# A change to a kernel

A Trainium2 kernel in Tile. Each change is traced through the code before it is run; then its result is given, and at the end why.

## The inputs

From the reference program:

~~~python
D_MODEL = 1024
BATCH = 1
SEQ = 256
DEPTH = 4
DEC_BATCH = 8
DEC_SEQ = 4
PAST_LEN = 2048
PAGE_SIZE = 128
N_MIXERS = 3
N_RET = (DEPTH + 2) // 3
N_SSD = (DEPTH + 1) // 3
N_GDN = DEPTH // 3
RET_HEADS = 4
RET_DK = D_MODEL // RET_HEADS
RET_DV = 2 * RET_DK
RET_QK = RET_HEADS * RET_DK
RET_V = RET_HEADS * RET_DV
RET_IN = 2 * RET_QK + 2 * RET_V
ROPE_BASE = 10000.0
SSD_INNER = 2 * D_MODEL
SSD_HEADDIM = 64
SSD_HEADS = SSD_INNER // SSD_HEADDIM
SSD_GROUPS = 8
SSD_STATE = 128
SSD_CONV_DIM = SSD_INNER + 2 * SSD_GROUPS * SSD_STATE
SSD_IN = SSD_INNER + SSD_CONV_DIM + SSD_HEADS
SSD_NORM_GROUP = SSD_INNER // SSD_GROUPS
GDN_KH = 8
GDN_VH = 16
GDN_DK = 128
GDN_DV = 128
GDN_KD = GDN_KH * GDN_DK
GDN_V = GDN_VH * GDN_DV
GDN_CONV_DIM = 2 * GDN_KD + GDN_V
GDN_IN = GDN_CONV_DIM + GDN_V + 2 * GDN_VH
CONV_W = 4
D_FF = 4 * D_MODEL
CHUNK = 64
RMS_EPS = 1e-6
kernel_name = "hybrid_retention_ssd_gdn_decoder_step"
~~~

The reference program's inputs, by name, type and shape:

~~~text
x_prompt: float32 [1, 256, 1024]
x_sample: float32 [8, 4, 1024]
state_ret: float32 [2, 8, 4, 256, 512]
state_ssd: float32 [1, 8, 32, 64, 128]
state_ssd_conv: float32 [1, 8, 3, 4096]
state_gdn: float32 [1, 8, 16, 128, 128]
state_gdn_conv: float32 [1, 8, 3, 4096]
norm_mix: float32 [4, 1024]
norm_mlp: float32 [4, 1024]
norm_final: float32 [1024]
ret_w_in: float32 [2, 1024, 6144]
ret_w_out: float32 [2, 2048, 1024]
ssd_w_in: float32 [1, 1024, 6176]
ssd_conv_w: float32 [1, 4, 4096]
ssd_conv_b: float32 [1, 4096]
ssd_dt_bias: float32 [1, 32]
ssd_a_log: float32 [1, 32]
ssd_d: float32 [1, 32]
ssd_norm: float32 [1, 2048]
ssd_w_out: float32 [1, 2048, 1024]
gdn_w_in: float32 [1, 1024, 6176]
gdn_conv_w: float32 [1, 4, 4096]
gdn_dt_bias: float32 [1, 16]
gdn_a_log: float32 [1, 16]
gdn_norm: float32 [1, 128]
gdn_w_out: float32 [1, 2048, 1024]
mlp_w_up: float32 [4, 1024, 4096]
mlp_w_down: float32 [4, 4096, 1024]
~~~

## The kernel

This version passes the check below. Parts that the changes do not touch are left out, as marked.

~~~python
import itertools
import numpy as np
from contextlib import ExitStack, nullcontext
import concourse.bass as bass
import concourse.tile as tile
from concourse import mybir
F32 = mybir.dt.float32
F32R = mybir.dt.float32r
I32 = mybir.dt.int32
AF = mybir.ActivationFunctionType
ALU = mybir.AluOpType
PSUM = bass.MemoryType.PSUM
D = 1024
SEQ = 256
DB, DS = 8, 4
NS = DB * DS
T = SEQ + NS
# ... lines 18 to 25 left out
RET_H, SSD_H, GDN_H = 4, 32, 16
# ... lines 27 to 29 left out
def make_consts():
# ... lines 31 to 42 left out
    dm = np.zeros((RET_H, 128, 416))
# ... lines 44 to 47 left out
        same = (ub[:, None] == ub[None, :]) & (ut[None, :] >= ut[:, None])
# ... lines 49 to 65 left out
    sel = np.zeros((128, 2))
# ... lines 67 to 85 left out
    s4 = sj & (jx[:, None] == jx[None, :])
# ... lines 87 to 93 left out
    lms = [s4 & (jt[:, None] // (2 * n) == jt[None, :] // (2 * n)) & ((jt // n % 2)[:, None] == 1) & ((jt // n % 2)[None, :] == 0)
           for n in (1, 2)]
    c["gdn_lms"] = np.stack(lms, axis=1).astype(f)
    same = jx[:, None] == ub[None, :]
    c["gdn_m4"] = np.stack([same & (jt[:, None] <= ut[None, :]), same & (ut[None, :] < jt[:, None])], axis=1).astype(f)
    u1 = np.zeros((128, 2, 128), f)
# ... lines 100 to 104 left out
def run(gen):
    for _ in gen:
        pass
class K:
    def __init__(self, ctx, tc, I, O, C, layers):
        self.tc, self.nc, self.I, self.O, self.C = tc, tc.nc, I, O, C
# ... lines 111 to 114 left out
        E = ctx.enter_context
        self.const = E(tc.tile_pool(name="const", bufs=1))
        self.xp = E(tc.tile_pool(name="xp", bufs=1))
        self.raw = E(tc.tile_pool(name="raw", bufs=2))
        self.wsp = E(tc.tile_pool(name="wsp", bufs=4))
# ... lines 120 to 123 left out
        def cload(name, shape=None, src=None):
            a = I[name] if src is None else src
            t = self.const.tile(list(a.shape) if shape is None else shape, F32, name="c_" + name)
            nc.sync.dma_start(t, a)
            return t
# ... lines 129 to 136 left out
        nc, I = self.nc, self.I
# ... lines 138 to 144 left out
        ps = self.ps("pv")
# ... lines 146 to 152 left out
    def ps(self, name, tag="m"):
        return self.psm.tile([128, 512], F32, name=name, tag=tag, bufs=2 if tag == "s" else 3)
# ... lines 155 to 158 left out
    def dense(self, xh, xl, w, evac, pre=None):
        nc, tc = self.nc, self.tc
        n, kt = w.shape[1], len(xh)
        cw = 2048 // kt
        sw = 1024 // kt
        for c0 in range(0, n, cw):
            cn = min(cw, n - c0)
            if pre is None:
                raw = self.raw.tile([128, kt, cn], F32, name="raw", tag="raw")
                with self.tc.high_priority(HP):
                    step = cn if self.started or c0 else sw
                    for s0 in range(0, cn, step):
                        nc.sync.dma_start(raw[:, :, s0:s0 + step],
                                          w[:, c0 + s0:c0 + s0 + step].rearrange("(k p) n -> p k n", p=128))
            else:
                raw = pre
            for s0 in range(0, cn, sw):
                sn = min(sw, cn - s0)
                hs, ls = [], []
                for kh in range(0, kt, kt // 2):
                    wh = self.wsp.tile([128, kt // 2, sn], F32R, name="wh", tag="wh")
                    wl = self.wsp.tile([128, kt // 2, sn], F32R, name="wl", tag="wl")
                    src = raw[:, kh:kh + kt // 2, s0:s0 + sn]
                    with self.tc.high_priority(HP):
                        nc.scalar.copy(wh, src)
                        first = self.hold.pop(0) if self.hold else None
                        with tc.issue_after(first.ins) if first else nullcontext():
                            nc.vector.tensor_tensor(out=wl, in0=src, in1=wh, op=ALU.subtract)
                    hs += [wh[:, k] for k in range(kt // 2)]
                    ls += [wl[:, k] for k in range(kt // 2)]
                for o in range(0, sn, 128):
                    os = slice(o, min(o + 128, sn))
                    self.ahead -= 1
                    if 0 <= self.ahead < 2:
                        ps = self.ps("psd", "s")[:, 0:T]
                    else:
                        ps = self.psd.tile([128, T], F32, name="psd", tag="d")
                    po = ps[:os.stop - o]
                    for k in range(kt):
                        nc.tensor.matmul(po, lhsT=hs[k][:, os], rhs=xh[k], start=(k == 0), stop=False)
                        nc.tensor.matmul(po, lhsT=hs[k][:, os], rhs=xl[k], start=False, stop=False)
                        self.last_mm = nc.tensor.matmul(po, lhsT=ls[k][:, os], rhs=xh[k], start=False,
                                                        stop=(k == kt - 1))
                    evac((c0 + s0 + o) // 128, ps)
                    yield kt * 3 * 0.124
# ... lines 204 to 223 left out
    def split(self, src, hi, lo):
        nc = self.nc
        nc.scalar.copy(hi, src)
        nc.vector.tensor_tensor(out=lo, in0=src, in1=hi, op=ALU.subtract)
    def rsqrt(self, ms, rows=slice(0, 128)):
        n = ms.shape[1]
        y = self.tmp.tile([128, 10], F32, name="rs_y", tag="rs_y", bufs=4)[:, 0:n]
        self.nc.gpsimd.tensor_tensor(out=y[rows], in0=ms[rows], in1=self.mhalf[rows].broadcast_to([rows.stop - rows.start, n]),
                                     op=ALU.pow)
        return y
    def norm_apply(self, rb):
        nc, nx = self.nc, self.nx
        for k in range(KT):
# ... lines 237 to 239 left out
            h = self.xp.tile([128, T], F32R, name=f"xh{k}", tag=f"xh{k}")
            l = self.xp.tile([128, T], F32R, name=f"xl{k}", tag=f"xl{k}")
            nc.scalar.activation(h, t, AF.Copy, scale=g)
# ... lines 243 to 247 left out
    def norm_add(self, k):
# ... lines 249 to 252 left out
        if k == KT - 1:
            sq = self.tf288("sq")
            nc.scalar.activation(sq, x, AF.Square)
            nc.vector.tensor_tensor(out=acc, in0=acc, in1=sq, op=ALU.add)
        if nx["g0"] < 64:
            h = self.xp.tile([128, T], F32R, name=f"xh{k}", tag=f"xh{k}")
            l = self.xp.tile([128, T], F32R, name=f"xl{k}", tag=f"xl{k}")
            nc.scalar.activation(h, x, AF.Copy, scale=g)
# ... lines 261 to 263 left out
        else:
            h = self.xp.tile([128, T], F32, name=f"xg{k}", tag=f"xh{k}")
            l = None
            if k < KT - 1:
                nc.scalar.activation(h, x, AF.Copy, scale=g)
            else:
                nc.vector.tensor_scalar(out=h, in0=x, scalar1=g, scalar2=None, op0=ALU.mult)
        nx["h"].append(h)
        nx["l"].append(l)
# ... lines 273 to 275 left out
        elif k < KT - 1:
            sq = self.tf288("sq")
            nc.scalar.activation(sq, x, AF.Square)
            nc.gpsimd.tensor_tensor(out=acc, in0=acc, in1=sq, op=ALU.add)
    def tok_rstd(self, acc, n, eps=EPS):
        nc = self.nc
        m = 3 * len(acc)
        ps = self.ps("ps_st", "s")
# ... lines 284 to 288 left out
        nc.vector.tensor_scalar(out=ms, in0=ps[:, 0:m], scalar1=1.0 / n, scalar2=eps, op0=ALU.mult, op1=ALU.add)
        return self.rsqrt(ms)
    def bcast(self, r, c):
        nc = self.nc
        ps = self.ps("ps_bc", "s")
        for g, (lo, hi) in enumerate(((0, 128), (128, 256), (256, 288))):
            rhs = self.ident if g < 2 else self.ident[:, 96:128]
            nc.tensor.matmul(ps[:, lo:hi], lhsT=r[:, 3 * c + g:3 * c + g + 1].broadcast_to([128, 128]), rhs=rhs,
                             start=True, stop=True)
        return ps
    def norm_finish(self):
        nc = self.nc
        r = self.tok_rstd([self.nx["acc"]], D)
        ps = self.bcast(r, 0)
        rb = self.xp.tile([128, T], F32, name="rb", tag="rb", bufs=2)
        nc.scalar.copy(rb, ps[:, 0:T])
        return rb
    def mixer(self, li):
        kind, j, i = self.layers[li]
        ctx = ExitStack()
        gen = (self.retention, self.ssd, self.gdn)[kind](ctx, j, i)
        next(gen)
        return ctx, gen
# ... lines 312 to 317 stand in the diff
            with tc.high_priority(1000):
                for h in range(2):
                    hs = slice(h * D // 2, (h + 1) * D // 2)
                    nc.sync.dma_start(xt[:, :, hs], I["x_prompt"][0].rearrange("(a p) d -> p a d", p=128)[:, :, hs])
                v = self.t128("norm_tok")[:32]
# ... lines 323 to 325 left out
                ps = self.ps("pv")
# ... lines 327 to 329 left out
            for k in range(KT):
                ps = self.ps("ps_x")
                ks = slice(k * 128, (k + 1) * 128)
# ... lines 333 to 339 left out
        next(cur[1])
        next(cur[1])
        for li in range(len(self.layers)):
            ctx, gen = cur
            run(gen)
# ... lines 345 to 350 left out
            with tc.tile_pool(name=f"mlp{i}", bufs=2) as mp:
                self.mlp(mp, i, 64 if last else self.layers[li + 1][2] * 8, None if last else cur[1])
        r = self.tok_rstd([self.nx["acc"]], D)
        with tc.tile_pool(name="fin", bufs=1) as fp:
# ... lines 355 to 357 left out
            for hlf in range(2):
                hs = slice(hlf * 512, (hlf + 1) * 512)
                for g, (lo, n) in enumerate(((0, 128), (128, 128), (256, 32))):
# ... lines 361 to 371 left out
                    else:
                        nc.scalar.activation(y[:n, g, hs], ps[:n, 0:512], AF.Copy, scale=sc[:n])
                nc.sync.dma_start(O["y_prompt"][0].rearrange("(a p) d -> p a d", p=128)[:, :, hs], y[:, 0:2, hs])
            for t in range(DS):
                nc.scalar.dma_start(O["y_sample"][:, t, :], y[t * DB:(t + 1) * DB, 2])
    def act_tiles(self):
        h = [self.actp.tile([128, T], F32R, name=f"ah{k}", tag=f"ah{k}") for k in range(KT)]
        l = [self.actp.tile([128, T], F32R, name=f"al{k}", tag=f"al{k}") for k in range(KT)]
        return h, l
    def add_out(self, k, ps):
        self.nc.vector.tensor_tensor(out=self.x[k], in0=self.x[k], in1=ps, op=ALU.add)
    def mlp(self, mp, i, nxt, consts):
        nc, I = self.nc, self.I
# ... lines 385 to 390 stand in the diff
                v = mp.tile([128, T], F32, name="v", tag="v")
                a = mp.tile([128, T], F32, name="a", tag="a")
                nc.scalar.activation(v, ps, AF.Relu)
# ... lines 394 to 400 stand in the diff
                nc.vector.tensor_tensor(out=rb2, in0=rb, in1=rb, op=ALU.mult)
            if q in (0, 2) and consts:
                next(consts)
            if q == 3:
                self.norm_start(nxt)
            def down(o, ps):
                t = self.t288("dn")
                nc.vector.tensor_tensor(out=t, in0=ps, in1=rb2, op=ALU.mult)
                e = nc.vector if q == 3 and o >= KT - 2 else nc.gpsimd
# ... lines 410 to 416 stand in the diff
    def w_out(self, w, m, act, i):
        if m == 3:
            self.norm_start(32 + i * 8)
        def ev(o, ps):
            self.add_out(o, ps)
            if m == 3:
                self.norm_add(o)
        yield from self.dense(act[0], act[1], w[m * 512:(m + 1) * 512, :], ev)
    def units(self, proj, chain, gate, fin, w, i, side=None):
# ... lines 426 to 436 left out
        run(proj(0))
# ... lines 438 to 445 left out
        run(out(3))
    def silu_gate(self, pool, ps, rb, tag):
# ... lines 448 to 455 left out
        nc.scalar.activation(th, gh, AF.Tanh, scale=0.5)
        nc.vector.scalar_tensor_tensor(out=sg, in0=th, scalar=1.0, in1=gh, op0=ALU.add, op1=ALU.mult)
        return sg
    def retention(self, ctx, j, i):
        nc, tc, I, O, C = self.nc, self.tc, self.I, self.O, self.C
        E = ctx.enter_context
# ... lines 462 to 471 left out
        nc.scalar.copy(rsum, istk)
        yield
        yield
        rp = E(tc.tile_pool(name=f"ret{i}", bufs=1))
        xh, xl = self.nx["h"], self.nx["l"]
        rb = cr = sr = None
        units = {}
        def proj(h):
# ... lines 480 to 482 left out
            for which, dst in ((0, q), (1, kk)):
                def ev(o, ps):
# ... lines 485 to 493 left out
                    else:
# ... lines 495 to 498 left out
                        nc.gpsimd.tensor_tensor(out=dst[:, 1], in0=dst[:, 1], in1=b, op=ALU.add)
                yield from self.dense(xh, xl, w[:, which * 1024 + h * 256:which * 1024 + (h + 1) * 256], ev)
# ... lines 501 to 511 left out
        def scan(h):
            u = units[h]
            q, kk, v = u["q"], u["k"], u["v"]
            dm = rp.tile([128, 416], F32, name="dm", tag="dm")
# ... lines 516 to 537 left out
            vst = rp.tile([128, 512], F32R, name="vst", tag="vst")
# ... lines 539 to 556 left out
            kst = rp.tile([128, 256], F32, name="kst", tag="kst")
# ... lines 558 to 581 left out
            ssq = rp.tile([128, 3], F32, name="ssq", tag="ssq", bufs=2)
# ... lines 583 to 603 left out
            for bp in range(4):
                S = rp.tile([128, 2, 2, 512], F32, name="S", tag="S", bufs=2)
# ... lines 606 to 612 left out
                for b in range(2):
# ... lines 614 to 616 left out
                    for z in range(2):
                        up = self.ps("ps_up")
# ... lines 619 to 655 left out
    def conv_setup(self, pool, w, buf):
# ... lines 657 to 659 left out
        with self.tc.tile_pool(name="bt", bufs=2) as bp:
# ... lines 661 to 750 left out
        V = nc.vector
        V.scalar_tensor_tensor(out=a, in0=x, scalar=-1.0, in1=x, op0=ALU.mult, op1=ALU.max)
        nc.scalar.activation(u, a, AF.Exp, scale=-1.0)
        V.tensor_scalar(out=a, in0=u, scalar1=2.0, scalar2=None, op0=ALU.add)
        V.reciprocal(a, a)
        V.tensor_tensor(out=s, in0=u, in1=a, op=ALU.mult)
        V.tensor_tensor(out=s2, in0=s, in1=s, op=ALU.mult)
        V.tensor_scalar(out=p, in0=s2, scalar1=1.0 / 17, scalar2=None, op0=ALU.mult)
        for k in (15, 13, 11, 9, 7, 5, 3):
            V.scalar_tensor_tensor(out=p, in0=p, scalar=1.0 / k, in1=s2, op0=ALU.add, op1=ALU.mult)
        V.scalar_tensor_tensor(out=p, in0=p, scalar=1.0, in1=s, op0=ALU.add, op1=ALU.mult)
        V.tensor_scalar(out=r, in0=x, scalar1=0.0, scalar2=None, op0=ALU.max)
        V.scalar_tensor_tensor(out=r, in0=p, scalar=2.0, in1=r, op0=ALU.mult, op1=ALU.add)
# ... lines 764 to 787 left out
    def ssd(self, ctx, j, i):
        nc, tc, I, O, C = self.nc, self.tc, self.I, self.O, self.C
        E = ctx.enter_context
        cp = E(tc.tile_pool(name=f"ssdc{i}", bufs=1))
        w = I["ssd_w_in"][j]
        V, A, G, PE = nc.vector, nc.scalar, nc.gpsimd, nc.tensor
        def cload(name):
            a = I[name]
            t = cp.tile(list(a.shape), F32, name="c_" + name)
            nc.sync.dma_start(t, a)
            return t
        tri, trs, tris, trss, istk, gmask = (cload(n) for n in
# ... lines 800 to 812 left out
        V.tensor_scalar(out=nea, in0=nea, scalar1=-1.0, scalar2=None, op0=ALU.mult)
        V.tensor_scalar(out=bias, in0=self.vec[:, 72:104], scalar1=0.5, scalar2=None, op0=ALU.mult)
        cw, cb = yield from self.conv_setup(cp, I["ssd_conv_w"][j], I["state_ssd_conv"][j])
        yield
        rp = E(tc.tile_pool(name=f"ssd{i}", bufs=1))
        xh, xl = self.nx["h"], self.nx["l"]
# ... lines 819 to 823 left out
        def bc3(ap, n):
            return ap.unsqueeze(2).broadcast_to([ap.shape[0], ap.shape[1], n])
        def bcm(ap, n):
            return ap.unsqueeze(1).broadcast_to([ap.shape[0], n, ap.shape[1]])
        tok = self.gates_tok(rp, xh, xl, w[:, 6144:6176], wg, rb)
        V.tensor_tensor(out=tok, in0=tok, in1=bcm(dtb, 3), op=ALU.add)
# ... lines 830 to 837 left out
        V.tensor_tensor(out=lab, in0=bc3(la2[0:32, 2, 0:32], DB), in1=bcm(self.maskb[0:32], 32), op=ALU.mult)
        ps = self.ps("ps_ct")
        def mm(o, l, r, start=True, stop=True):
            PE.matmul(o, lhsT=l, rhs=r, start=start, stop=stop)
# ... lines 842 to 863 left out
        ps = self.ps("ps_cT")
# ... lines 865 to 870 left out
        V.scalar_tensor_tensor(out=cts, in0=cth, scalar=self.sel[:64, 0:1], in1=ps[:64, 0:T], op0=ALU.mult, op1=ALU.add)
# ... lines 872 to 881 left out
        def scan(m):
# ... lines 883 to 940 left out
            for g in range(2):
# ... lines 942 to 945 left out
                S = [rp.tile([128, DB, 128], F32, name="S", tag="S", bufs=3) for q in range(2)]
# ... lines 947 to 960 left out
                for q in range(2):
                    for bh in range(2):
                        up = self.ps("ps_up")
                        mm(up, xwt[:, (2 * g + q) * 128:(2 * g + q + 1) * 128],
                           bm[:, 4 * bh:4 * bh + 4].rearrange("p b n -> p (b n)"))
                        if bh == 0:
                            for b in range(4):
                                A.activation(S[q][:, 4 * bh + b], S[q][:, 4 * bh + b], AF.Copy,
                                             scale=dec[:, 4 * m + 2 * g + q, 4 * bh + b:4 * bh + b + 1])
                            s4 = S[q][:, 4 * bh:4 * bh + 4].rearrange("p b n -> p (b n)")
# ... lines 971 to 980 left out
            for g in range(2):
                gs = slice(64 * g, 64 * g + 64)
                V.tensor_tensor(out=yis[gs].rearrange("p (h d) -> p h d", d=64),
                                in0=yi[gs, 0:256].rearrange("p (h d) -> p h d", d=64),
                                in1=bc3(ect[gs, 8 * m + 4 * g:8 * m + 4 * g + 4], 64), op=ALU.mult)
            yv = []
            for pr in range(4):
                g = pr // 2
                y = self.ps("ps_y")
                Ps = []
                for r in range(2):
                    hl = 2 * pr + r
                    h = 8 * m + hl
                    bc = self.ps("ps_cbc", "s")
                    mm(bc[:, 0:T], e2[:, h:h + 1].broadcast_to([64, 128]), cts)
                    Et = rp.tile([128, 416], F32, name="Et", tag="Et", bufs=3)
                    for (o, n, src, gi) in ((160, 128, 0, 0), (0, 128, 128, 1), (128, 32, 256, 2)):
                        A.activation(Et[:, o:o + n], bc[:, src:src + n], AF.Relu, scale=-1.0, bias=ct[:, gi, h:h + 1])
                    A.activation(Et[:, 288:416], bc[:, 128:256], AF.Exp, bias=rc0[:, h:h + 1])
                    A.activation(Et[:, 0:288], Et[:, 0:288], AF.Exp, scale=-1.0)
# ... lines 1001 to 1003 left out
                    cs = slice(64 * hl, 64 * hl + 64)
# ... lines 1005 to 1007 left out
                    Ps.append(P)
                mm(y[:, 256:288], yis[64 * g:64 * g + 64, (pr % 2) * 128:(pr % 2 + 1) * 128], istk[64 * g:64 * g + 64],
                   True, False)
                for r in range(2):
                    hl = 2 * pr + r
                    mm(y[64 * r:64 * r + 64, 256:288], xds[0:32, 64 * hl:64 * hl + 64], Ps[r][0:32, 128:160], False, True)
                t = rp.tile([128, T], F32, name="yv", tag=f"yv{pr}")
                V.scalar_tensor_tensor(out=t, in0=xs[pr], scalar=dsk[:, 4 * m + pr:4 * m + pr + 1], in1=y[:, 0:T],
                                       op0=ALU.mult, op1=ALU.add)
                yv.append(t)
            ps = self.ps("ps_ps")
            for pr in range(4):
                for tt in range(2):
                    mm(ps[:, pr * 128:(pr + 1) * 128], xw[:, tt, pr * 128:(pr + 1) * 128], btok[:, tt, pr // 2],
                       tt == 0, tt == 1)
            pst = rp.tile([128, 4, 128], F32, name="pst", tag="k2", bufs=2)
            A.copy(pst.rearrange("p a b -> p (a b)"), ps)
            nc.sync.dma_start(O["p_ssd"][j, 0, hs].rearrange("(q r) p n -> (r p) q n", r=2), pst)
            u["y"] = yv
            yield YS[5]
        def gate(m):
            sgs = []
            def ev(o, ps):
                sgs.append(self.silu_gate(rp, ps, st["rb"], f"sg{o}"))
            yield from self.dense(xh, xl, w[:, m * 512:(m + 1) * 512], ev)
            units[m]["sg"] = sgs
        def fin(m, ah, al):
            u = units.pop(m)
            acc = []
            for a in range(4):
                y = u["y"][a]
                G.tensor_tensor(out=y, in0=y, in1=u["sg"][a], op=ALU.mult)
                if a % 2 == 0:
                    acc.append(rp.tile([128, T], F32, name="gacc", tag=f"gacc{a}"))
                    A.activation(acc[-1], y, AF.Square)
                else:
                    sq = self.tf288("gsq")
                    A.activation(sq, y, AF.Square)
                    V.tensor_tensor(out=acc[-1], in0=acc[-1], in1=sq, op=ALU.add)
# ... lines 1047 to 1049 left out
            for g in range(2):
                ps = self.bcast(r, g)
                for q in range(2):
# ... lines 1053 to 1057 left out
                    self.split(o, ah[a], al[a])
        self.units(proj, scan, gate, fin, I["ssd_w_out"][j], i)
    def gdn(self, ctx, j, i):
        nc, tc, I, O, C = self.nc, self.tc, self.I, self.O, self.C
        E = ctx.enter_context
        cp = E(tc.tile_pool(name=f"gdnc{i}", bufs=1))
        w = I["gdn_w_in"][j]
        V, A, G, PE = nc.vector, nc.scalar, nc.gpsimd, nc.tensor
        ident = self.ident
        def cload(name):
            a = I[name]
# ... lines 1069 to 1076 stand in the diff
        e2 = cp.tile([64, 16], F32R, name="e2")
        dtb = self.rowbc(cp, "dtb", I["gdn_dt_bias"][j], 16)
        nea = self.rowbc(cp, "nea", I["gdn_a_log"][j], 16)
        wg = self.gates_load(cp, w[:, 6144:6176])
        yield
        A.copy(e2, istk)
        A.activation(nea, nea, AF.Exp)
        V.tensor_scalar(out=nea, in0=nea, scalar1=-1.0, scalar2=None, op0=ALU.mult)
        cw, cb = yield from self.conv_setup(cp, I["gdn_conv_w"][j], I["state_gdn_conv"][j])
        yield
        rp = E(tc.tile_pool(name=f"gdn{i}", bufs=1))
        xh, xl = self.nx["h"], self.nx["l"]
        gk = rp.tile([128, DB, 128], F32, name="gk", tag="vm", bufs=2).rearrange("p a b -> p (a b)")
# ... lines 1090 to 1097 left out
        def bc3(ap, n):
            return ap.unsqueeze(2).broadcast_to([ap.shape[0], ap.shape[1], n])
        def bcm(ap, n):
            return ap.unsqueeze(1).broadcast_to([ap.shape[0], n, ap.shape[1]])
        def mm(o, l, r, start=True, stop=True):
            PE.matmul(o, lhsT=l, rhs=r, start=start, stop=stop)
        def small(name, *sh):
            return rp.tile([128] + list(sh), F32, name=name)
        tok = self.gates_tok(rp, xh, xl, w[:, 6144:6176], wg, rb)
        beta, g = small("beta", 3, 16), small("g", 3, 16)
        ax = self.t128("ax")[:, 0:48].rearrange("p (g h) -> p g h", g=3)
        A.activation(beta, tok[:, :, 0:16], AF.Tanh, scale=0.5)
        V.tensor_scalar(out=beta, in0=beta, scalar1=0.5, scalar2=0.5, op0=ALU.mult, op1=ALU.add)
        V.tensor_tensor(out=ax, in0=tok[:, :, 16:32], in1=bcm(dtb, 3), op=ALU.add)
        sp = self.softplus(rp, ax.rearrange("p g h -> p (g h)"), 48)
        V.tensor_tensor(out=g, in0=sp.rearrange("p (g h) -> p g h", g=3), in1=bcm(nea, 3), op=ALU.mult)
        gd = small("gd", 2, 2, 32)
# ... lines 1115 to 1117 left out
        g2, b2 = small("g2", 4), small("b2", 4)
        for q in range(4):
            qs = slice(32 * q, 32 * q + 32)
# ... lines 1121 to 1123 left out
        V.tensor_tensor(out=gb, in0=bcm(g[0:32, 2], DB), in1=bc3(self.maskb[0:32], 16), op=ALU.mult)
        ps = self.ps("ps_gc")
        for tt in range(2):
            mm(ps[:, 16 * tt:16 * tt + 16], tri, g[:, tt])
            mm(ps[:, 36 + 16 * tt:52 + 16 * tt], trs, g[:, tt])
        mm(ps[:, 32:36], t4i, g2)
# ... lines 1130 to 1141 stand in the diff
        V.scalar_tensor_tensor(out=nbe, in0=beta[:, 1], scalar=-1.0, in1=eg1, op0=ALU.mult, op1=ALU.mult)
        V.scalar_tensor_tensor(out=nbe2, in0=b2, scalar=-1.0, in1=eg2, op0=ALU.mult, op1=ALU.mult)
        ps = self.ps("ps_cT")
        for tt in range(2):
            mm(ps[:64, 128 * tt:128 * tt + 128], gd[:, tt].rearrange("p d h -> p (d h)"), tri)
        cth = rp.tile([64, 256], F32R, name="cth")
        cts = rp.tile([64, 256], F32R, name="cts")
        A.copy(cth, ps[:64, 0:256])
        V.scalar_tensor_tensor(out=cts, in0=cth, scalar=self.sel[:64, 0:1], in1=ps[:64, 0:256], op0=ALU.mult, op1=ALU.add)
        units = {}
        Ye = rp.tile([128, 8, 128], F32, name="Ye")
        G.memset(Ye, 0.0)
        T64 = rp.tile([64, 8, 64], F32, name="T64")
        G.memset(T64, 0.0)
        def proj(m):
# ... lines 1157 to 1159 left out
            for (c0, dst) in ((m * 256, [qk[:, 0], qk[:, 1]]), (1024 + m * 256, [qk[:, 2], qk[:, 3]]), (2048 + m * 512, v)):
                yield from self.conv_dense(rp, xh, xl, w[:, c0:c0 + len(dst) * 128], c0 // 128, rb, cw, cb, None, dst, tails, tl)
            units[m] = {"qk": qk, "v": v, "tails": tails}
        def kt(name, tag, bufs, shape=(128, 4, 128)):
# ... lines 1164 to 1166 left out
        def prep(m):
# ... lines 1168 to 1170 left out
            for kh in range(2):
                ps = self.ps("ps_dif", "s")
                h0 = 4 * m + 2 * kh
                for r in range(2):
                    mm(ps[:, r * 256:(r + 1) * 256], e2[:, h0 + r:h0 + r + 1].broadcast_to([64, 128]), cts)
                Et = rp.tile([128, 2, 2, 128], F32, name="Et", tag=f"Et{kh}")
                pv = ps.rearrange("p (r t y) -> p r t y", r=2, t=2)
                for r in range(2):
                    for tt in range(2):
                        A.activation(Et[:, r, tt], pv[:, r, tt], AF.Abs, bias=nct[:, tt, h0 + r:h0 + r + 1])
                er = rp.tile([128, 2, 128], F32, name="er", tag="er")
                A.activation(er, pv[:, :, 1], AF.Exp)
                e_ = Et.rearrange("p r t y -> p (r t y)")
                A.activation(e_, e_, AF.Exp, scale=-1.0)
                G.tensor_tensor(out=qd[:, 2 * kh:2 * kh + 2], in0=er, in1=bcm(qk[:, kh, 128:256], 2), op=ALU.mult)
                Es.append(Et)
# ... lines 1187 to 1189 left out
            mm(ps[:, 0:32], b32, rb2)
            e1 = rp.tile([128, 32], F32, name="e1", tag="e1")
            V.tensor_scalar(out=e1, in0=ps[:, 0:32], scalar1=gc[:, 32 + m:33 + m], scalar2=None, op0=ALU.subtract)
            A.activation(e1, e1, AF.Abs)
            A.activation(e1, e1, AF.Exp, scale=-1.0)
            self.conv_state(rp, u["tails"], O["p_gdn_conv"][j], O["s_gdn_conv"][j], "on", 2)
            ssq = rp.tile([128, 10], F32, name="ssq", tag="ssq", bufs=2)
            kt_ = kt("ktok", "vn", 1)
            for z in range(2):
                ps = self.ps("ps_qk")
                for tt in range(2):
                    for a in range(2):
                        o = (2 * tt + a) * 128
                        PE.transpose(ps[:, o:o + 128], qk[:, 2 * z + a, tt * 128:(tt + 1) * 128], ident)
                sq = rp.tile([128, 4, 128], F32, name="sq", tag="sq")
                A.activation(flat(sq), ps, AF.Square)
                if z:
                    A.copy(flat(kt_), ps)
                V.reduce_sum(ssq[:, 4 * z:4 * z + 4], sq, axis=mybir.AxisListType.X)
            ps = self.ps("ps_qs")
            for a in range(2):
                for q in range(4):
                    mm(ps[32 * q:32 * q + 32, a * 128:(a + 1) * 128], qk[:, 2 * a + q // 2, SEQ:T], ident)
# ... lines 1213 to 1219 stand in the diff
            eq = rp.tile([128, 5], F32, name="eq", tag="eq", bufs=2)
            rk2 = rp.tile([128, 5], F32, name="rk2", tag="rk2")
            rk = self.rsqrt(ssq)
            G.tensor_scalar(out=eq[:, 0:4], in0=ssq[:, 0:4], scalar1=128.0 * EPS, scalar2=None, op0=ALU.mult)
            G.tensor_scalar(out=eq[:, 4:5], in0=ssq[:, 8:9], scalar1=128.0 * EPS, scalar2=None, op0=ALU.mult)
            gm = kt("gm", "gm", 1, (128, 2, 2, 256))
            for tt in range(2):
                ps = self.ps("ps_gram")
                ts = slice(tt * 128, tt * 128 + 128)
                for kh in range(2):
                    mm(ps[:, kh * 256:kh * 256 + 256], qk[:, 2 + kh, ts], qk[:, kh:4:2, ts])
                V.tensor_tensor(out=gm[:, tt], in0=ps.rearrange("p (h y) -> p h y", h=2), in1=bcm(gmask, 2), op=ALU.mult)
            ps2 = self.ps("ps_gram2")
            for q in range(4):
                cs = slice(32 * q, 32 * q + 32)
# ... lines 1235 to 1241 left out
            hs = slice(4 * m, 4 * m + 4)
            def two(ap):
                return ap.unsqueeze(len(ap.shape)).broadcast_to(list(ap.shape) + [2])
# ... lines 1245 to 1260 left out
            for b in range(4):
                bs = slice(32 * b, 32 * b + 32)
                A.copy(Lc[bs], L[bs, :, bs])
            for kh in range(2):
                for r in range(2):
                    G.tensor_tensor(out=Es[kh][:, r], in0=Es[kh][:, r], in1=gm[:, :, kh, 0:128], op=ALU.mult)
            Ls = rp.tile([128, 32, 32], F32, name="Ls", tag="vm", bufs=2)
            V.transpose(Ls, Lc.rearrange("p t y -> p y t").unsqueeze(2).broadcast_to([128, 32, 4, 8]))
            X = rp.tile([128, 32, 8], F32, name="X", tag="X")
            V.tensor_copy(X, xi0)
            for i_ in range(31):
                n, kk = 31 - i_, i_ // 4 + 1
                t = Lc.rearrange("p t y -> p (t y)")[:, 0:n * kk].rearrange("p (n k) -> p n k", k=kk)
                V.tensor_tensor(out=t, in0=bc3(Ls[:, i_, i_ + 1:32], kk), in1=bcm(X[:, i_, 0:kk], n), op=ALU.mult)
# ... lines 1275 to 1277 left out
            for b in range(4):
                bs = slice(32 * b, 32 * b + 32)
                V.transpose(Ye[bs, :, bs], Tm[bs])
            for b in range(2):
                bs = slice(32 * b, 32 * b + 32)
                G.tensor_copy(T64[bs, :, bs], Tm[bs])
            sm = rp.tile([128, 2, 32], F32, name="sm", tag="sm")
            V.tensor_tensor(out=sm[:, 0], in0=ps2[:, 0:32], in1=i4, op=ALU.mult)
            V.scalar_tensor_tensor(out=sm[:, 1], in0=ps2[:, 32:64], scalar=sc2[:, 0:1], in1=s4, op0=ALU.mult, op1=ALU.mult)
            V.tensor_tensor(out=sm, in0=sm, in1=bcm(e1, 2), op=ALU.mult)
            yield YG[2]
            kd, vbs = kt("kd", "gm", 1, (128, 2, 4, 128)), []
            for tt in range(2):
                G.tensor_tensor(out=kd[:, tt].rearrange("p (k r) y -> p k r y", r=2),
                                in0=kt_[:, 2 * tt:2 * tt + 2].unsqueeze(2).broadcast_to([128, 2, 2, 128]),
                                in1=ek[:, tt, hs].rearrange("p (k r) -> p k r", r=2).unsqueeze(3).broadcast_to([128, 2, 2, 128]),
                                op=ALU.mult)
                ps = self.ps("ps_v")
                for h in range(4):
                    PE.transpose(ps[:, h * 128:(h + 1) * 128], v[h][:, tt * 128:(tt + 1) * 128], ident)
                vb = kt("vb", "vb", 2)
                for h in range(4):
                    A.activation(vb[:, h], ps[:, h * 128:(h + 1) * 128], AF.Copy, scale=be1[:, tt, h:h + 1])
                vbs.append(vb)
# ... lines 1302 to 1305 left out
            A.activation(vb2, ps[:, 0:128], AF.Copy, scale=sc2[:, 1:2])
# ... lines 1307 to 1310 left out
            def expand(k, t):
                G.tensor_tensor(out=t.rearrange("p (c y) -> p c y", c=4), in0=bcm(sm[:, 1], 4),
                                in1=lms[:, k].rearrange("p (c y) -> p c y", c=4), op=ALU.mult)
            expand(0, t)
            V.tensor_tensor(out=Tm2, in0=ident, in1=t, op=ALU.subtract)
            PE.transpose(ps[:, 0:128], Tm2, ident)
            yield YG[4]
            Y2 = rp.tile([128, 128], F32, name="Y2", tag="Y2")
            A.copy(Y2, ps[:, 0:128])
# ... lines 1320 to 1323 left out
            A.copy(W2, ps[:, 128:256])
# ... lines 1325 to 1328 left out
            G.tensor_tensor(out=at2.rearrange("p (c y) -> p c y", c=4), in0=bcm(sm[:, 0], 4),
                            in1=b32.rearrange("p (c y) -> p c y", c=4), op=ALU.mult)
            u.update(Tm=Tm, L=L, at=Es, qd=qd, kd=kd, vb=vbs, ncf=ncf, eq=eq, sc2=sc2, Y2=Y2, x4=x4, vb2=vb2, at2=at2)
        def sample(m):
            u = units[m]
            while "x4" not in u:
                yield None
            qk, Y2, x4, vb2, at2, sc2, eq = (u[n] for n in ("qk", "Y2", "x4", "vb2", "at2", "sc2", "eq"))
            on2 = u["on2"] = rp.tile([128, 128], F32, name="on2", tag="on2")
            for pr in range(2):
# ... lines 1339 to 1349 stand in the diff
                kS = rp.tile([128, 2, 64], F32, name="kS", tag="kS", bufs=2)
                for a in range(2):
                    A.copy(kS[:, a].rearrange("p (h t b) -> p h b t", h=2, b=DB), pv[:, :, :, 4 * a:4 * a + 4])
                pu = self.ps("ps_u2", "s")
                for a in range(2):
                    mm(pu[hp, a * 128:(a + 1) * 128], kS[:, a], ident)
                qo, r2, o2 = (rp.tile([128, 128], F32, name=n_, tag=n_) for n_ in ("qo", "r2", "o2"))
                V.scalar_tensor_tensor(out=r2[hp], in0=pu[hp, 128:256], scalar=sc2[hp, 2:3], in1=vb2[hp], op0=ALU.mult,
                                       op1=ALU.add)
                A.activation(qo[hp], pu[hp, 0:128], AF.Copy, scale=eg2[hp, m:m + 1])
                yield 1.0
                pn = self.ps("ps_n2", "s")
# ... lines 1362 to 1398 stand in the diff
                V.scalar_tensor_tensor(out=ms[hp], in0=oo[hp], scalar=1.0 / 128, in1=eq[hp, 4:5], op0=ALU.mult, op1=ALU.add)
                r = self.rsqrt(ms, hp)
                A.activation(on2[hp], o2[hp], AF.Copy, scale=r[hp])
        def loop(m):
            u = units[m]
            hs = slice(4 * m, 4 * m + 4)
# ... lines 1405 to 1411 left out
            for c in range(2):
                lo = slice(64 * c, 64 * c + 32)
# ... lines 1414 to 1416 left out
            for t in range(8):
                for c in range(2):
                    lo = slice(64 * c, 64 * c + 32)
                    mm(ps[lo, 32 * t:32 * t + 32], Tm[lo, t], W[lo, t])
            for c in range(2):
                lo = slice(64 * c, 64 * c + 32)
                A.copy(Ye[lo, :, 64 * c + 32:64 * c + 64], ps[lo, 0:256].rearrange("p (t y) -> p t y", t=8))
# ... lines 1424 to 1434 left out
            A.copy(Ye[0:64, :, 64:128], ps[0:64].rearrange("p (t y) -> p t y", t=8))
            yield YG[9]
            on = []
            def solve(tt, r):
# ... lines 1439 to 1442 left out
                A.copy(flat(vn), ps)
# ... lines 1444 to 1449 left out
            def output(tt, vn, S):
                po = self.ps("ps_o")
                for h in range(4):
                    h_ = slice(h * 128, (h + 1) * 128)
# ... lines 1454 to 1461 left out
                V.scalar_tensor_tensor(out=ms.rearrange("p (k r) -> p k r", r=2), in0=oo.rearrange("p (k r) -> p k r", r=2),
                                       scalar=1.0 / 128, in1=bc3(eq[:, 2 * tt:2 * tt + 2], 2), op0=ALU.mult, op1=ALU.add)
                r = self.rsqrt(ms)
                t = kt("on", "on", 2)
                for h in range(4):
                    A.activation(t[:, h], po[:, h * 128:(h + 1) * 128], AF.Copy, scale=r[:, h:h + 1])
                on.append(t)
# ... lines 1469 to 1472 left out
            A.copy(flat(S1), ps)
            Sd = kt("Sd", "Sd", 1)
            G.tensor_tensor(out=Sd, in0=S1, in1=bc3(cd[:, hs], 128), op=ALU.mult)
# ... lines 1476 to 1481 left out
            for h in range(4):
                V.scalar_tensor_tensor(out=r1[:, h], in0=ps[:, h * 128:(h + 1) * 128], scalar=ncf[:, h:h + 1], in1=r1[:, h],
                                       op0=ALU.mult, op1=ALU.add)
# ... lines 1485 to 1488 left out
            V.tensor_tensor(out=flat(Sd), in0=flat(Sd), in1=ps, op=ALU.add)
            nc.sync.dma_start(O["p_gdn"][j, 0, hs].rearrange("h k v -> k h v"), Sd)
# ... lines 1491 to 1493 left out
        def gate(m):
            sgs = []
            def ev(o, ps):
                sgs.append(self.silu_gate(rp, ps, st["rb"], f"sg{o}"))
            yield from self.dense(xh, xl, w[:, 4096 + m * 512:4096 + (m + 1) * 512], ev)
            units[m]["sg"] = sgs
        def fin(m, ah, al):
            u = units.pop(m)
            on = u["on"] + [u["on2"]]
            for h in range(4):
                hp = slice(32 * h, 32 * h + 32)
                ps = self.ps("ps_oT")
                PE.transpose(ps[:, 0:128], on[0][:, h], ident)
                PE.transpose(ps[:, 128:256], on[1][:, h], ident)
                PE.transpose(ps[:, 256:288], on[2][hp], ident[hp, hp])
                o = self.tf288("o")
                V.scalar_tensor_tensor(out=o, in0=ps[:, 0:T], scalar=self.vec[:, 120:121], in1=u["sg"][h],
                                       op0=ALU.mult, op1=ALU.mult)
                self.split(o, ah[h], al[h])
            yield 0.0
        def scan(m):
# ... lines 1515 to 1520 stand in the diff
    ("p_gdn", (1, 1, 16, 128, 128)), ("p_gdn_conv", (1, 1, 3, CONV_D)),
    ("s_ret", (2, DB, 4, 256, 512)), ("s_ssd", (1, DB, 32, 64, 128)), ("s_ssd_conv", (1, DB, 3, CONV_D)),
    ("s_gdn", (1, DB, 16, 128, 128)), ("s_gdn_conv", (1, DB, 3, CONV_D)),
]
def trunk(tc, I, O, C, layers):
    with ExitStack() as ctx:
        K(ctx, tc, I, O, C, layers).run()
def kernel(**inputs):
    import concourse.bacc as bacc
    from concourse.bass_utils import run_bass_kernel_spmd
    C = make_consts()
# ... lines 1532 to 1534 left out
    I = {n: nc.dram_tensor(n, a.shape, mybir.dt.from_np(a.dtype), kind="ExternalInput").ap()
         for n, a in arrays.items()}
    O = {n: nc.dram_tensor(n, s, F32, kind="ExternalOutput").ap() for n, s in OUTS}
    layers = [(kind, j, i) for i, (kind, j) in enumerate(LAYERS)]
    with tile.TileContext(nc) as tc:
        trunk(tc, I, O, C, layers)
    r = run_bass_kernel_spmd(nc, [arrays], core_ids=[0])
    return tuple(r.results[0][n] for n, _ in OUTS)
~~~

## The check

Each version is built for the chip and then run in the instruction-level simulator with its race detector on. The run must end, and the outputs must be finite and agree with the reference within bounds. A version can fail by a data race, a semaphore race, a deadlock, NaN or inf, wrong values, a read of memory that it has not written, or a refusal by the build. The simulator fills memory that was never written with NaN and refuses most reads of bytes that still belong to an earlier tile. Tile gives a tile its slot at its first write; tiles of one tag take their slots in the order in which the code first writes them, while other ready work may be reordered; a deadlock over slots is found when the kernel is built.

## Change 1, to the kernel above

~~~diff
--- before.py
+++ after.py
@@ -312,6 +312,11 @@
     def run(self):
         nc, tc, I, O = self.nc, self.tc, self.I, self.O
         self.x = [self.xp.tile([128, T], F32, name=f"x{k}", tag=f"x{k}") for k in range(KT)]
+        self.late = {"x4": self.xp.tile([128, 4, 2, 128], F32, name="lkv", tag="lkv"),
+                     "cd": self.xp.tile([128, 128], F32, name="lcd", tag="lcd")}
+        for t in self.late.values():
+            nc.gpsimd.memset(t, 0.0)
+        self.later = None
         with tc.tile_pool(name="inp", bufs=1) as ip:
             xt = ip.tile([128, 2, D], F32, name="xt")
             xs = ip.tile([NS, D], F32, name="xs")
@@ -385,6 +390,11 @@
         xh, xl = self.nx["h"], self.nx["l"]
         acc0 = self.nx
         rb2 = None
+        late = self.later(mp) if self.later else iter(())
+        self.later = None
+        def blocks(gen):
+            for _ in gen:
+                next(late, None)
         for q in range(4):
             ah, al = self.act_tiles()
             def up(o, ps):
@@ -394,7 +404,7 @@
                 nc.gpsimd.tensor_tensor(out=a, in0=v, in1=v, op=ALU.mult)
                 nc.scalar.activation(ah[o], v, AF.Square)
                 nc.vector.tensor_tensor(out=al[o], in0=a, in1=ah[o], op=ALU.subtract)
-            run(self.dense(xh, xl, I["mlp_w_up"][i, :, q * 1024:(q + 1) * 1024], up))
+            blocks(self.dense(xh, xl, I["mlp_w_up"][i, :, q * 1024:(q + 1) * 1024], up))
             if q == 0:
                 rb = self.norm_finish()
                 rb2 = mp.tile([128, T], F32, name="rb2", bufs=1)
@@ -410,7 +420,8 @@
                 e.tensor_tensor(out=self.x[o], in0=self.x[o], in1=t, op=ALU.add)
                 if q == 3:
                     self.norm_add(o)
-            run(self.dense(ah, al, I["mlp_w_down"][i, q * 1024:(q + 1) * 1024, :], down))
+            blocks(self.dense(ah, al, I["mlp_w_down"][i, q * 1024:(q + 1) * 1024, :], down))
+        run(late)
     def act_quarter(self, m):
         return [[self.actp.tile([128, T], F32R, name=f"a{p}{k}", tag=f"a{p}{4 * (m % 2) + k}") for k in range(4)]
                 for p in "hl"]
@@ -1069,8 +1080,7 @@
             t = cp.tile(list(a.shape), F32, name="c_" + name)
             nc.sync.dma_start(t, a)
             return t
-        b32, lms, gmask, m4, xi0, u1 = (cload(n) for n in (
-            "gdn_b32", "gdn_lms", "gdn_gm", "gdn_m4", "gdn_x0", "gdn_u1"))
+        b32, lms, gmask, m4, xi0 = (cload(n) for n in ("gdn_b32", "gdn_lms", "gdn_gm", "gdn_m4", "gdn_x0"))
         i4, s4 = m4[:, 0], m4[:, 1]
         istk = cp.tile([64, 16], F32, name="istk")
         nc.sync.dma_start(istk, I["ssd_istk"][0:64, 0:16])
@@ -1130,12 +1140,13 @@
         mm(ps[:, 68:72], t4s, g2)
         mm(ps[:, 72:88], self.ones, g[:, 1])
         mm(ps[:, 88:216], self.ones[0:32], gb.rearrange("p b h -> p (b h)"))
-        gc, ge = small("gc", 36), small("ge", 216)
+        gc, ge = small("gc", 36), small("ge", 88)
         A.copy(gc, ps[:, 0:36])
-        A.activation(ge, ps[:, 0:216], AF.Exp)
+        A.activation(ge, ps[:, 0:88], AF.Exp)
+        late = self.late
+        A.activation(late["cd"], ps[:, 88:216], AF.Exp)
         eg1, eg2, ek, ek2 = ge[:, 16:32], ge[:, 32:36], ge[:, 36:68].rearrange("p (t h) -> p t h", t=2), ge[:, 68:72]
         cd = ge[:, 72:88]
-        cd2 = ge[:, 88:216].rearrange("p (b h) -> p b h", b=DB)
         nct = small("nct", 2, 16)
         V.tensor_scalar(out=nct.rearrange("p t h -> p (t h)"), in0=gc[:, 0:32], scalar1=-1.0, scalar2=None, op0=ALU.mult)
         nbe, nbe2 = small("nbe", 16), small("nbe2", 4)
@@ -1213,7 +1224,7 @@
             sq = rp.tile([128, 4, 128], F32, name="sq", tag="sq")
             A.activation(flat(sq)[:, 0:256], ps[:, 0:256], AF.Square)
             V.reduce_sum(ssq[:, 8:10], sq[:, 0:2], axis=mybir.AxisListType.X)
-            x4 = rp.tile([128, 2, 128], F32, name="x4", tag="x4")
+            x4 = late["x4"][:, m]
             A.activation(x4[:, 0], ps[:, 128:256], AF.Copy, scale=ek2[:, m:m + 1])
             yield YG[0]
             V.tensor_scalar(out=ssq, in0=ssq, scalar1=EPS, scalar2=None, op0=ALU.add)
@@ -1339,11 +1350,9 @@
                 hp = slice(64 * pr, 64 * pr + 64)
                 pT = self.ps("ps_kS", "s")
                 pv = pT[:, 0:128].rearrange("p (h b c) -> p h b c", h=2, b=DB)
-                Sts = []
                 for h in range(2):
                     St = rp.tile([128, DB, 128], F32, name="St", tag="St", bufs=3)
                     nc.sync.dma_start(St, I["state_gdn"][j, :, 4 * m + 2 * pr + h].rearrange("b k v -> k b v"))
-                    Sts.append(St)
                     for b in range(DB):
                         mm(pv[:, h, b], St[:, b], qk[:, pr:4:2, SEQ + b:T:DB])
                     yield 1.8
@@ -1362,37 +1371,10 @@
                 mm(pn[hp, 0:128], Y2[hp, hp], r2[hp])
                 A.copy(x4[hp, 1], pn[hp, 0:128])
                 yield 1.0
-                ps = self.ps("ps_x4", "s")
-                for h in range(2):
-                    mm(ps[:, 256 * h:256 * h + 256], u1[hp, h], x4[hp].rearrange("p a k -> p (a k)"))
-                pv = ps.rearrange("p (h a k) -> p h a k", h=2, a=2)
-                xh4 = rp.tile([128, 2, 2, 128], F32R, name="xh4", tag="xh4")
-                kst = rp.tile([128, 2, 128], F32R, name="kst", tag="kst")
-                vst = rp.tile([128, 2, 128], F32, name="vst", tag="vst")
-                A.copy(xh4.rearrange("p h a k -> p (h a k)"), ps)
-                V.scalar_tensor_tensor(out=vst, in0=xh4[:, :, 1], scalar=self.sel[:, 0:1], in1=pv[:, :, 1],
-                                       op0=ALU.mult, op1=ALU.add)
-                V.scalar_tensor_tensor(out=kst, in0=xh4[:, :, 0], scalar=self.sel[:, 1:2], in1=pv[:, :, 0],
-                                       op0=ALU.mult, op1=ALU.add)
                 po = self.ps("ps_o2", "s")
                 mm(po[hp, 0:128], at2[hp, hp], x4[hp, 1])
                 V.tensor_tensor(out=o2[hp], in0=qo[hp], in1=po[hp, 0:128], op=ALU.add)
                 yield 1.0
-                for h in range(2):
-                    hl = 2 * pr + h
-                    vm = rp.tile([128, DB, 128], F32R, name="vm", tag="vm", bufs=2)
-                    G.tensor_tensor(out=vm, in0=bcm(vst[:, h], DB), in1=bc3(self.maskb, 128), op=ALU.mult)
-                    St = Sts[h]
-                    for bh in range(2):
-                        up = self.ps("ps_up", "s")
-                        mm(up, kst[:, h], vm[:, 4 * bh:4 * bh + 4].rearrange("p b n -> p (b n)"))
-                        for b in range(4):
-                            bb = 4 * bh + b
-                            A.activation(St[:, bb], St[:, bb], AF.Copy, scale=cd2[:, bb, 4 * m + hl:4 * m + hl + 1])
-                        s4_ = St[:, 4 * bh:4 * bh + 4].rearrange("p b n -> p (b n)")
-                        V.tensor_tensor(out=s4_, in0=s4_, in1=up, op=ALU.add)
-                    nc.sync.dma_start(O["s_gdn"][j, :, 4 * m + hl].rearrange("b k v -> k b v"), St)
-                    yield 0.5
                 oo = rp.tile([128, 1], F32, name="oo1", tag="oo1", bufs=2)
                 A.activation(qo[hp], o2[hp], AF.Square, accum_out=oo[hp])
                 ms = rp.tile([128, 1], F32, name="ms1", tag="ms1", bufs=2)
@@ -1515,6 +1497,56 @@
             yield from prep(m)
             yield from loop(m)
         self.units(proj, scan, gate, fin, I["gdn_w_out"][j], i, sample)
+        self.later = lambda pool: self.gdn_states(pool, j)
+    def gdn_states(self, pool, j):
+        nc, I, O = self.nc, self.I, self.O
+        V, A, G, PE = nc.vector, nc.scalar, nc.gpsimd, nc.tensor
+        x4, cd = self.late["x4"], self.late["cd"].rearrange("p (b h) -> p b h", b=DB)
+        u1 = pool.tile([128, 2, 128], F32, name="u1", bufs=1)
+        nc.sync.dma_start(u1, I["gdn_u1"])
+        Sts = []
+        def load(hd):
+            St = pool.tile([128, DB, 128], F32, name="St", tag="St", bufs=4)
+            nc.sync.dma_start(St, I["state_gdn"][j, :, hd].rearrange("b k v -> k b v"))
+            Sts.append(St)
+        load(0)
+        load(1)
+        yield
+        for hd in range(GDN_H):
+            m, pr, h = hd // 4, hd % 4 // 2, hd % 2
+            if hd + 2 < GDN_H:
+                load(hd + 2)
+            if h == 0:
+                hp = slice(64 * pr, 64 * pr + 64)
+                ps = self.ps("ps_x4", "s")
+                for q in range(2):
+                    PE.matmul(ps[:, 256 * q:256 * q + 256], lhsT=u1[hp, q], rhs=x4[hp, m].rearrange("p a k -> p (a k)"),
+                              start=True, stop=True)
+                pv = ps.rearrange("p (h a k) -> p h a k", h=2, a=2)
+                xh4 = pool.tile([128, 2, 2, 128], F32R, name="xh4", tag="xh4")
+                kst = pool.tile([128, 2, 128], F32R, name="kst", tag="kst")
+                vst = pool.tile([128, 2, 128], F32, name="vst", tag="vst")
+                A.copy(xh4.rearrange("p h a k -> p (h a k)"), ps)
+                V.scalar_tensor_tensor(out=vst, in0=xh4[:, :, 1], scalar=self.sel[:, 0:1], in1=pv[:, :, 1],
+                                       op0=ALU.mult, op1=ALU.add)
+                V.scalar_tensor_tensor(out=kst, in0=xh4[:, :, 0], scalar=self.sel[:, 1:2], in1=pv[:, :, 0],
+                                       op0=ALU.mult, op1=ALU.add)
+                yield
+            vm = pool.tile([128, DB, 128], F32R, name="vm", tag="vm")
+            G.tensor_tensor(out=vm, in0=vst[:, h].unsqueeze(1).broadcast_to([128, DB, 128]),
+                            in1=self.maskb.unsqueeze(2).broadcast_to([128, DB, 128]), op=ALU.mult)
+            St = Sts[hd]
+            for b in range(DB):
+                A.activation(St[:, b], St[:, b], AF.Copy, scale=cd[:, b, hd:hd + 1])
+            yield
+            for bh in range(2):
+                up = self.ps("ps_up", "s")
+                PE.matmul(up, lhsT=kst[:, h], rhs=vm[:, 4 * bh:4 * bh + 4].rearrange("p b n -> p (b n)"), start=True,
+                          stop=True)
+                s4 = St[:, 4 * bh:4 * bh + 4].rearrange("p b n -> p (b n)")
+                V.tensor_tensor(out=s4, in0=s4, in1=up, op=ALU.add)
+            nc.sync.dma_start(O["s_gdn"][j, :, hd].rearrange("b k v -> k b v"), St)
+            yield
 OUTS = [
     ("y_prompt", (1, SEQ, D)), ("y_sample", (DB, DS, D)),
     ("p_ret", (2, 1, 4, 256, 512)), ("p_ssd", (1, 1, 32, 64, 128)), ("p_ssd_conv", (1, 1, 3, CONV_D)),
~~~

### Trace

1. The hunks in order.
- `run`: two tiles in `xp`, `lkv` [128,4,2,128] and `lcd` [128,128], both zeroed by GpSimd; `self.later = None`.
- `mlp` head: takes the generator `late` from `self.later(mp)` or an empty iterator; defines `blocks`.
- `mlp` up and down: `run(self.dense(...))` becomes `blocks(...)`; `run(late)` at the end.
- `gdn` constants: `u1` is no longer loaded.
- `gdn` gates: `ge` shrinks from 216 to 88 columns; columns 88:216 of the PSUM tile go to `late["cd"]`; `cd2` is gone.
- `prep`: `x4` becomes `late["x4"][:, m]`.
- `sample`, two hunks: the list `Sts` and the state update are removed, with their uses of tag `s` and tags `xh4`, `kst`, `vst`, `vm`.
- After `units`: `self.later` is set, and `gdn_states` is added, with tiles `u1`, `St` (4), `xh4`, `kst`, `vst`, `vm` (2 each) in the MLP pool.

2. The late tiles. Are all bytes written before being read, under these names? `nc.gpsimd.memset(t, 0.0)` writes both wholly in `run`, ahead of any mixer. Both are SBUF and legal for GpSimd. Then `A.activation(late["cd"], ps[:, 88:216], AF.Exp)` writes 128 columns from 128 columns. The matmul `mm(ps[:, 88:216], self.ones[0:32], ...)` wrote those columns. Closed.

3. The shrunken `ge`. Remaining views are 16:32, 32:36, 36:68, 68:72 and 72:88. The largest end is 88, which equals the new width. The one printed reader of `cd2` is in the removed block, as is the one printed user of the constant `u1`. Other uses would have to lie in left-out lines marked as untouched; no printed line shows one.

4. `x4` across units. For m = 0, `x4 = late["x4"][:, 0]` is a [128,2,128] view. `A.activation(x4[:, 0], ps[:, 128:256], ...)` fills its key half on 128 partitions. `A.copy(x4[hp, 1], pn[hp, 0:128])` fills the value half for partitions 0–63 at pr = 0 and 64–127 at pr = 1. For m = 3 the view is the last 1 KiB. Does a later unit overwrite an earlier one before the deferred read? The index m separates them: four units of 1 KiB each. The old tile had one slot; this one keeps all four for the MLP. `u.update(... x4=x4 ...)` still passes the same name to `sample`. Closed.

5. The shortened `sample`. `kS`, `pu`, `r2`, `pn`, the write of `x4[hp, 1]`, then `mm(po[hp, 0:128], at2[hp, hp], x4[hp, 1])`. The matmul still follows the copy it needs, and Tile makes that semaphore. The two `St` loads per pr are now read only by the matmuls into `pv`, so three slots are released sooner. No remaining line reads `Sts`, `vst` or `kst` there. Removed `s` tiles were allocated and consumed inside the block, so nothing waits on them.

6. When does the deferred work run? `self.units(...)` is an ordinary call with `run(...)` inside, so `self.later` is set only after all sixteen heads' `x4` are traced. The main loop does `run(gen)` and then `self.mlp(mp, i, ...)`. With DEPTH 4 there is one GDN layer, third in the reference's mixer order, so its MLP takes the generator and sets `self.later = None`. The other three get `iter(())`, where `next(late, None)` returns None. The gdn pools may be closed by then; does `gdn_states` touch them? It reads `late`, `sel`, `maskb`, its own `pool` and DRAM only. Closed.

7. Trip count. A dense pass over 1024 columns gives 8 yields; 4 quarters times 2 passes give 64 calls of `next`. The generator yields once after the first loads, then per head 2, and one more for each of 8 pairs: 1 + 32 + 8 = 41. It finishes inside the quarters, and `run(late)` covers any remainder before the pool closes. Nothing is dropped.

8. Head indices. hd = 0: m 0, pr 0, h 0. hd = 7: m 1, pr 1, h 1, old index 4·1 + 2·1 + 1 = 7. hd = 15: m 3, pr 1, h 1. The `cd` view is "p (b h)" with b of 8 and h of 16, the same split as the removed `cd2`. At odd hd, `kst` and `vst` keep the pair's tiles from the even trip, and `[:, h]` picks the second head. This matches the old loop.

9. The matmul operands. `u1[hp, q]` is [64,128] and `x4[hp, m]` flattens to [64,256], both F32 and both starting at partition 0 or 64. The output is columns 0:256 and 256:512 of one 2 KiB bank. The Skill's PSUM page says that `first_mm` clears bits, not data, over the bank; each half is one `start=True, stop=True` matmul, so nothing is accumulated across the clear. The update matmul has `kst[:, h]` [128,128] and `vm` of 4·128 = 512 columns, both F32R: exactly one bank.

10. Engines. GpSimd reads `vst` and `maskb`, both SBUF, and writes `vm`; it never sees PSUM. VectorE's `scalar_tensor_tensor` has one PSUM tensor, `pv`, plus SBUF `xh4` and a pointer scalar; the add has only `up` in PSUM. That keeps the one-PSUM-input limit in the Skill's PSUM page. ScalarE scales `St` in place with a [128,1] column.

11. Values. The old order scaled each 4-batch half after the matmul was issued; now all eight are scaled first, and then `up` is added. In both cases the sum is St·cd + up. The state is reloaded from `I["state_gdn"]`, an input that no printed line writes, so the fresh copy equals the old one. Stores go to disjoint heads of `s_gdn`, each once.

12. Slots of `St`. Heads 0 and 1 load first; at hd = 0 head 2, at hd = 1 head 3, at hd = 2 head 4 into the slot of head 0. Head 0's store was issued in trip 0, before that load in code, so its release depends on nothing later. At hd = 13 head 15 loads; at 14 and 15 no load. `xh4`, `kst`, `vst`: pair 2 needs pair 0's slot, whose last reader is pair 0's work, already traced. `vm` likewise.

13. Does tag `s` close a cycle with the MLP? Each `ps_x4` and `up` is filled and consumed between two yields, and a dense block's `psd`, even from `s`, is evacuated by `evac` before its yield. `norm_finish` comes after `blocks` of q = 0 returns, so `ps_st` follows earlier `up` tiles whose readers need only `St`, `kst` and `vm`. None depends on a later dense block, including the high-priority weight splits. The `high_priority` and `issue_after` scopes end before dense's yield, so they do not capture the inserted code. No cycle is found.

14. Space. The MLP pool gains St 16, vm 8, xh4 4, kst 2, vst 2 and u1 1, which is 33 KiB, only while that pool is open. Shared printed tiles there are modest: `raw` 16 KiB, `wsp` 16 KiB, activations and `x` under 50 KiB. The gdn phase drops u1 1, ge 0.5, x4 1, xh4 2, kst 1 and vst 1 KiB, or 6.5, against 4.5 KiB gained in `xp`. The ret and ssd phases gain the 4.5 KiB with nothing dropped; their totals cannot be formed, since many tiles are in left-out lines. This remains a small risk of a refusal.

15. Weighing. The riskiest new access is the read of `x4[hp, m]` and `cd` long after the gdn pools end; `late["x4"][:, m]` in `xp`, written per unit, closes it. Indices, slots, operands and arithmetic agree with the removed block. The forecast is a pass, with the unseen SBUF total of the other mixers as the main remaining doubt.

Verdict before the run: it passes the check (chance of passing: 86 in 100).

### Result

The version passed the check. It also gave the right result on a Trainium2 chip.

## Why change 1 passed

A near version deadlocked:

~~~text
DeadlockException: Deadlock detected!
Tile x4_90 (needed by I-165, InstTensorCopy from kernel.py::341) is waiting for a slot of tag 'x4' (without tag= or offset=, a tile's tag is its name) of pool 'xp' (bufs=1); all of that tag's slots are held by x4_94.
Tile ssq_2261 (needed by I-2262, InstMemset from kernel.py::594) is waiting for a slot of tag 'ssq' (without tag= or offset=, a tile's tag is its name) of pool 'ret0' (bufs=2); all of that tag's slots are held by ssq_1390, ssq_668.
[cut]
~~~

From that version to this one:

~~~diff
--- before.py
+++ after.py
@@ -313,6 +313,6 @@
         nc, tc, I, O = self.nc, self.tc, self.I, self.O
         self.x = [self.xp.tile([128, T], F32, name=f"x{k}", tag=f"x{k}") for k in range(KT)]
-        self.late = {"x4": self.xp.tile([128, 4, 2, 128], F32, name="x4", tag="x4"),
-                     "cd": self.xp.tile([128, 128], F32, name="cd", tag="cd")}
+        self.late = {"x4": self.xp.tile([128, 4, 2, 128], F32, name="lkv", tag="lkv"),
+                     "cd": self.xp.tile([128, 128], F32, name="lcd", tag="lcd")}
         for t in self.late.values():
             nc.gpsimd.memset(t, 0.0)
~~~

The change could most easily have broken over a tag in pool `xp`. There `self.x` uses `tag=f"x{k}"`, so one residual tile has tag `x4`, with one slot (`bufs=1`). The passing version tags the carried tile `lkv`, which matches no printed `xp` tag.

The near version tagged it `x4`. The `memset` on `self.late` is the first write in code, so the carried tile takes the only slot. Its last reader is `x4[hp, m]` in `gdn_states`, within the GDN layer's MLP. That work needs the residual stream first, and residual tile 4 cannot be written until the slot is freed.

The message pins the pair: `x4_90`, needed by I-165, waits in `xp` on `x4_94`. The numbers fit eight residual tiles 86 to 93 created first, then the carried tile at 94. The `ssq` wait in `ret0` is likely a consequence of the same stall. Nothing in the printed part of the message names `cd`; whether its rename to `lcd` was needed is not run.

The deciding rule comes from the message: all tiles of one tag share that tag's slots in the pool.

The trace in hindsight. The forecast was right. Steps 4, 7, 8, 11 and 12 carry the unit, trip, head, value and `St`-slot arguments, and their counts hold on recount. No step compared the new `xp` tags with `x{k}`, so the trace missed the tag that decides the near version, in one of the two lines that differ; step 13 tested slot cycles only for tag `s`.

Step 6 is false where it says the generator reads "`late`, `sel`, `maskb`, its own `pool` and DRAM only": it also writes and reads PSUM tiles from `self.psm` through `self.ps("ps_x4", "s")` and `self.ps("ps_up", "s")`.

Step 14's doubt rested on left-out totals; the pass settles that the build found space. Step 3's doubt about unseen readers of the removed names is settled too.

To carry over. When a tile is added to a long-lived pool, compare its tag with every tag there, including those generated by f-strings: an early-written, long-held tile can occupy the only slot another tile needs.
